# A change to a kernel

A Trainium2 kernel in Tile. Each change is traced through the code before it is run; then its result is given, and at the end why.

## The inputs

From the reference program:

~~~python
D_MODEL = 2048
BATCH = 1
SEQ = 512
DEPTH = 1
MIX_WIDTH = D_MODEL
CONV_WIDTH = MIX_WIDTH // 2
CONV_GROUP = 128
CONV_KSIZE = 3
HEAD_DIM = 128
N_HEADS = (MIX_WIDTH - CONV_WIDTH) // HEAD_DIM
N_KV = 2
GROUP_R = N_HEADS // N_KV
ATTN_WIDTH = N_HEADS * HEAD_DIM
KV_WIDTH = N_KV * HEAD_DIM
CMP_BLOCK = 32
CMP_STRIDE = 16
CMP_HIDDEN = 2 * HEAD_DIM
SEL_BLOCK = 64
SEL_TOP_N = 16
WINDOW = 512
Q_BLOCK = 128
ROPE_THETA = 10000.0
D_FF = -(-8 * D_MODEL // (3 * 256)) * 256
IN_WIDTH = 3 * CONV_WIDTH + ATTN_WIDTH + 6 * KV_WIDTH + 3 * N_HEADS
EPS = 1e-6
NEG_INF = -1e30
FORCE_BONUS = 1e4
kernel_name = 'hymba_conv_nsa_adaln_block'
_drawn_inputs = setup_inputs
def setup_inputs(seed: int = 0) -> dict:
    key = jax.random.key(seed)
    ks = jax.random.split(key, 24)
    f32 = jnp.float32
    L = DEPTH
    def nrm(k, shape, s):
        return jax.random.normal(k, shape, f32) * s
    def gain(k, shape):
        return 1.0 + 0.02 * jax.random.normal(k, shape, f32)
    return {
        'x': nrm(ks[0], (BATCH, SEQ, D_MODEL), 1.0),
        'c': nrm(ks[1], (BATCH, D_MODEL), 1.0),
        'positions': jnp.broadcast_to(jnp.arange(SEQ, dtype=jnp.int32), (BATCH, SEQ)),
        'ada_w': nrm(ks[2], (L, D_MODEL, 6 * D_MODEL), 0.5 * D_MODEL ** -0.5),
        'ada_b': nrm(ks[3], (L, 6 * D_MODEL), 0.01),
        'norm_mix': gain(ks[4], (L, D_MODEL)),
        'norm_ffn': gain(ks[5], (L, D_MODEL)),
        'w_in': nrm(ks[6], (L, D_MODEL, IN_WIDTH), D_MODEL ** -0.5),
        'conv_w': nrm(ks[7], (L, CONV_KSIZE, CONV_WIDTH), CONV_KSIZE ** -0.5),
        'cmp_pe_k': nrm(ks[8], (L, CMP_BLOCK, HEAD_DIM), 0.1),
        'cmp_k_w1': nrm(ks[9], (L, CMP_BLOCK, HEAD_DIM, CMP_HIDDEN), (CMP_BLOCK * HEAD_DIM) ** -0.5),
        'cmp_k_b1': nrm(ks[10], (L, CMP_HIDDEN), 0.01),
        'cmp_k_w2': nrm(ks[11], (L, CMP_HIDDEN, HEAD_DIM), CMP_HIDDEN ** -0.5),
        'cmp_pe_v': nrm(ks[12], (L, CMP_BLOCK, HEAD_DIM), 0.1),
        'cmp_v_w1': nrm(ks[13], (L, CMP_BLOCK, HEAD_DIM, CMP_HIDDEN), (CMP_BLOCK * HEAD_DIM) ** -0.5),
        'cmp_v_b1': nrm(ks[14], (L, CMP_HIDDEN), 0.01),
        'cmp_v_w2': nrm(ks[15], (L, CMP_HIDDEN, HEAD_DIM), CMP_HIDDEN ** -0.5),
        'q_norm': gain(ks[16], (L, HEAD_DIM)),
        'k_norm': gain(ks[17], (L, 3, HEAD_DIM)),
        'out_norm_conv': gain(ks[18], (L, CONV_WIDTH)),
        'out_norm_attn': gain(ks[19], (L, ATTN_WIDTH)),
        'w_out': nrm(ks[20], (L, MIX_WIDTH, D_MODEL), MIX_WIDTH ** -0.5),
        'ffn_w1': nrm(ks[21], (L, D_MODEL, D_FF), D_MODEL ** -0.5),
        'ffn_w3': nrm(ks[22], (L, D_MODEL, D_FF), D_MODEL ** -0.5),
        'ffn_w2': nrm(ks[23], (L, D_FF, D_MODEL), D_FF ** -0.5),
    }
def setup_inputs(seed=0):
    import zlib
    import numpy as np
    out = dict(_drawn_inputs(seed))
    spreads = {}
    factors = {'ada_b': 3.836,
     'norm_mix': 7.184,
     'norm_ffn': 8.0,
     'cmp_pe_k': 8.0,
     'cmp_k_b1': 8.0,
     'cmp_pe_v': 3.921,
     'cmp_v_b1': 64.0,
     'q_norm': 8.0,
     'k_norm': 8.0,
     'out_norm_conv': 24.874,
     'out_norm_attn': 24.633}
    for name, (base, spread) in spreads.items():
        noise = np.random.default_rng([zlib.crc32(name.encode()), seed]).standard_normal(out[name].shape)
        drawn = base * np.exp(spread * noise) if base else spread * noise
        out[name] = __import__('jax').numpy.asarray(drawn.astype(out[name].dtype))
    for name, factor in factors.items():
        out[name] = (out[name] * factor).astype(out[name].dtype)
    return out
~~~

## The kernel

This version passes the check below. Parts that the changes do not touch are left out, as marked.

~~~python
import itertools
from contextlib import ExitStack
import numpy as np
import concourse.bass as bass
import concourse.tile as tile
from concourse import mybir
from concourse._compat import with_exitstack
F32 = mybir.dt.float32
F32R = mybir.dt.float32r
I32 = mybir.dt.int32
AF = mybir.ActivationFunctionType
ALU = mybir.AluOpType
AX = mybir.AxisListType.X
PSUM = bass.MemoryType.PSUM
P = 128
D = 2048
S = 512
NT = S // P
KC = D // P
HD = 128
NH = 8
NKV = 2
R = NH // NKV
FF = 5632
IN_W = 5656
CMP_BLOCK = 32
CMP_STRIDE = 16
NC_ = (S - CMP_BLOCK) // CMP_STRIDE + 1
NP_ = NKV * NC_
EPS = 1e-6
# ... lines 31 to 37 stand in the diff
PI2_C = float(np.float32(2 * np.pi - PI2_A - PI2_B))
ROUND = 1.5 * 2.0 ** 23
PI_IN = 3.1415925
def shape_constants():
    q = np.arange(P)
    ident = np.eye(P, dtype=np.float32)
    causal = np.where(q[None, :] <= q[:, None], 0.0, NEG).astype(np.float32)
    t = np.arange(NT)[None, :, None] * P + q[:, None, None]
    end = np.arange(32)[None, None, :] * CMP_STRIDE + CMP_BLOCK - 1
    seen = (end <= t) & (np.arange(32)[None, None, :] < NC_)
    c01 = seen.astype(np.float32).reshape(P, NT * 32)
    cadd = np.where(seen, 0.0, NEG).astype(np.float32).reshape(P, NT * 32)
    half = np.arange(0, HD, 2, dtype=np.float32) / np.float32(HD)
# ... lines 51 to 57 stand in the diff
    nc = tc.nc
    w_in, ada_w, w_out = a["w_in"][0], a["ada_w"][0], a["w_out"][0]
    w1, w3, w2 = a["ffn_w1"][0], a["ffn_w3"][0], a["ffn_w2"][0]
    x = a["x"][0]
    def pool(name, bufs=1, stack=ctx, **kw):
        return stack.enter_context(tc.tile_pool(name=name, bufs=bufs, reuse_waits="tile", **kw))
    cp = pool("const")
    def rings(stack, raw, split):
        return (pool("raw", raw, stack=stack), pool("hi", split, stack=stack), pool("lo", split, stack=stack))
    latest = {}
    def note(what):
        latest[what] = nc.cur_bb.bb.instructions[-1]
# ... lines 70 to 74 left out
    def load_split(ring, src, ko, n, raw=None):
        m = ko * n
        if raw is None:
# ... lines 78 to 80 left out
        nc.scalar.copy(hi[:, :m], raw[:, :m])
# ... lines 82 to 85 left out
    def mm3(ps, lhs, rhs, first, last):
        nc.tensor.matmul(ps, lhs[0], rhs[1], start=first, stop=False)
        nc.tensor.matmul(ps, lhs[1], rhs[0], start=False, stop=False)
        nc.tensor.matmul(ps, lhs[0], rhs[0], start=False, stop=last)
    def weave(work, side, n):
        due = 0.0
        for _ in work:
            due += n
            while due >= 1:
                next(side, None)
                due -= 1
        for _ in side:
            pass
    def rows(w, k0, ko, c0, n):
        return w[k0 * P:(k0 + ko) * P, c0:c0 + n].rearrange("(k p) n -> p k n", p=P)
    def parts():
        hi = act.tile([P, S], F32R, tag="ahi", name="ahi")
        lo = act.tile([P, S], F32R, tag="alo", name="alo")
        return hi, lo
    def rsqrt(dst, ss, width):
        nc.scalar.activation(dst, ss, AF.Sqrt, scale=1.0 / width, bias=eps_t)
        nc.vector.reciprocal(dst, dst)
    ring = rings(ctx, 4, 3)
    accp = pool("acc", 1)
    xy = pool("xy", 4)
    act_ = ExitStack()
    act = pool("act", KC, stack=act_)
    def big():
        return xy.tile([P, D], F32, tag="xy", name="xy")
    st0 = ExitStack()
    sp = pool("start", 1, stack=st0)
    cT = cp.tile([P, KC], F32, name="cT")
    nc.sync.dma_start(cT, a["c"].rearrange("b (p k) -> p (b k)", p=P))
    nc.scalar.activation(cT, cT, AF.Silu)
    xts = []
    for i in range(NT):
        xt = big()
# ... lines 123 to 129 stand in the diff
    o = 2 * P + 2 * NT * 32
    inv, ones = const[:, o:o + HD // 2], const[:, o + HD // 2:o + HD // 2 + P]
    eps_t = cp.tile([P, 1], F32, name="eps_t")
    nc.vector.memset(eps_t, EPS)
    ROWS = {"norm_mix": KC, "norm_ffn": KC, "out_norm_conv": 8, "conv_w": 24, "out_norm_attn": 8}
    nrow = sum(ROWS.values())
    NB6 = 6 * KC
    cols = cp.tile([P, nrow], F32, name="cols")
    bcol = cp.tile([P, NB6], F32, name="bcol")
    gsc = cp.tile([P, 2, KC], F32, name="gsc")
    shf = cp.tile([P, 2, KC], F32, name="shf")
    gac = cp.tile([P, KC], F32, name="gac")
    gfc = cp.tile([P, KC], F32, name="gfc")
    gts = cp.tile([P, NT, 3 * NH], F32, name="gts")
    ada_v = ada_w.rearrange("(p k) n -> p k n", k=KC)
    def ada_steps(ring, width, c0, n, bias=False):
        acc = accp.tile([P, 512], F32, tag="acc0", name="acc0")[:, :n]
        step = min(width // n, KC)
        yield acc
        if bias:
            nc.gpsimd.memset(acc, 0.0)
            nc.sync.dma_start(acc[0:1, :], a["ada_b"][:, c0:c0 + n])
        for k0 in range(0, KC, step):
            raw = ring.tile([P, width], F32, tag="araw", name="araw")
            rv = raw[:, :step * n].rearrange("p (k n) -> p k n", k=step)
            nc.sync.dma_start(rv, ada_v[:, k0:k0 + step, c0:c0 + n])
            for k in range(k0, k0 + step):
                w, s = rv[:, k - k0, :], cT[:, k:k + 1]
                if k == 0 and not bias:
                    nc.vector.tensor_scalar(acc, w, s, None, op0=ALU.mult)
                else:
                    nc.vector.scalar_tensor_tensor(acc, w, s, acc, op0=ALU.mult, op1=ALU.add)
            yield
    def ada(*args, **kw):
        steps = ada_steps(*args, **kw)
        acc = next(steps)
        for _ in steps:
            pass
        return acc
    def column_sums(psum_tile, acc):
        ps = psum_tile()
        for c in range(4):
            cs = slice(c * P, (c + 1) * P)
            nc.tensor.transpose(ps[:, cs], acc[:, cs], ident)
        return ps.rearrange("p (c q) -> p c q", c=4)
    def ada_cols(psum_tile, acc, which, m, k0, n):
        ps = column_sums(psum_tile, acc)
        d = (gsc if m else shf)[:, which, k0:k0 + n]
        b0 = (which * 3 + m) * KC + k0
        nc.vector.reduce_sum(d, ps, axis=AX)
        nc.vector.tensor_add(d, d, bcol[:, b0:b0 + n])
        if m:
            g0 = at[("norm_mix", "norm_ffn")[which]] + k0
            nc.vector.scalar_tensor_tensor(d, d, 1.0, cols[:, g0:g0 + n], op0=ALU.add, op1=ALU.mult)
    spare = []
    def sums_stream():
        jobs = [(lambda acc, n=n: gate_cols(acc, n, 0, gac), 2 * D + n * 512) for n in range(4)]
        for j in range(8):
            m = 1 - j % 2
            jobs.append((lambda acc, m=m, j=j: ada_cols(main if j == 7 else aux, acc, 1, m, j // 2 * 4, 4), (3 + m) * D + j // 2 * 512))
        at_job, late = 0, None
        for e, (turn_, c0) in enumerate(jobs):
            acc = accp.tile([P, 512], F32, tag=f"acc{e % 2}", name=f"acc{e % 2}")
            for k in range(KC):
                w = spare[0]()
                with tc.issue_after(latest["load"]):
                    nc.sync.dma_start(w, ada_v[:, k, c0:c0 + 512])
                with tc.issue_after(latest["lo"]):
                    if k:
                        nc.vector.scalar_tensor_tensor(acc, w, cT[:, k:k + 1], acc, op0=ALU.mult, op1=ALU.add)
                    else:
# ... lines 201 to 206 stand in the diff
    def gate_steps(temp, lag):
        for n in range(4):
            acc = accp.tile([P, 512], F32, tag="acc0", name="acc0")
            for k in range(KC):
                w = temp() if k else acc
                with tc.issue_after(latest["load"]):
                    nc.sync.dma_start(w, ada_v[:, k, 5 * D + n * 512:5 * D + (n + 1) * 512])
                for _ in range(lag // 2):
                    yield
                with tc.issue_after(latest["hi"]):
                    nc.scalar.activation(w, w, AF.Copy, scale=cT[:, k:k + 1])
                if k:
                    nc.gpsimd.dma_start(acc, w, accum_op=ALU.add)
# ... lines 220 to 244 stand in the diff
        if k0 >= KC:
            return
# ... lines 247 to 273 stand in the diff
            ps = column_sums(aux, acc)
        d = mod[:, :, k0:k0 + STEP]
        b = bcol.rearrange("p (b k) -> p b k", k=KC)[:, 0:2, k0:k0 + STEP]
        nc.vector.reduce_sum(d, ps.rearrange("p (m c) q -> p m c q", m=2), axis=AX)
        nc.vector.scalar_tensor_tensor(d, d, 1.0, b, op0=ALU.mult, op1=ALU.add)
        g = cols[:, at["norm_mix"] + k0:at["norm_mix"] + k0 + STEP]
        nc.vector.scalar_tensor_tensor(d[:, 1, :], d[:, 1, :], 1.0, g, op0=ALU.add, op1=ALU.mult)
    first = start_steps(0)
    vrow = sp.tile([nrow, P], F32, name="vrow")
    brow = sp.tile([NB6, P], F32, name="brow")
    at, r0 = {}, 0
# ... lines 285 to 291 left out
    for dst, src, n in ((cols, vrow, nrow), (bcol, brow, NB6)):
        ps = aux()
        nc.tensor.transpose(ps[:, :n], src, ident[:n, :n])
        nc.vector.tensor_copy(dst, ps[:, :n])
    dgs = []
    for i in range(NT):
        xt = xts[i]
        ss = sp.tile([P, 1], F32, name=f"ss{i}")
        sh = sp.tile([P, 2], F32, name=f"sh{i}")
        for m in range(2):
            junk = sp.tile([P, D // 2], F32, tag="junk", name="junk")
            nc.scalar.activation(junk, xt[:, m * D // 2:(m + 1) * D // 2], AF.Square, accum_out=sh[:, m:m + 1])
        nc.vector.tensor_add(ss, sh[:, 0:1], sh[:, 1:2])
        rsqrt(ss, ss, D)
        dg = sp.tile([P, P], F32, name=f"dg{i}")
        nc.vector.tensor_scalar(dg, ident, ss, None, op0=ALU.mult)
        dgs.append(dg)
    for _ in range(4):
# ... lines 310 to 321 stand in the diff
    for k in range(KC):
        ps = aux()
        for i in range(NT):
            nc.tensor.matmul(ps[:, i * P:(i + 1) * P], xts[i][:, k * P:(k + 1) * P], dgs[i], start=True, stop=True)
        t = act.tile([P, S], F32, tag="alo", name="xnT")
        nc.scalar.copy(t, ps)
        xnT.append(t)
# ... lines 329 to 342 stand in the diff
            for k in range(k0, k0 + n):
                nc.scalar.activation((hT[k][0], hs[k - k0])[j], xnT[k], AF.Identity, scale=mod[:, 1, k:k + 1],
                                     bias=mod[:, 0, k:k + 1])
# ... lines 346 to 352 stand in the diff
                token += [(c0, dst, ends[ends.index(k0 + n) - 1], k, []) for k in range(ends[ends.index(k0 + n) - 1], k0 + n, 2)]
        later = iter(token)
        def split_next():
            for c0, _, _, k, to in itertools.islice(later, 1):
                to.append(start_split(k, c0, 512))
        for j in range(2):
            for c in range(4):
                cs = slice(c * P, (c + 1) * P)
                for kk in range(n):
                    hi, lo = hT[k0 + kk]
                    if j:
                        nc.tensor.matmul(ps_kv[c], w[0][:, kk, cs], lo, start=False, stop=k0 + kk == KC - 1)
                    else:
                        nc.tensor.matmul(ps_kv[c], w[1][:, kk, cs], hi, start=k0 + kk == 0, stop=False)
                        nc.tensor.matmul(ps_kv[c], w[0][:, kk, cs], hi, start=False, stop=False)
                if j or c % 2:
# ... lines 369 to 376 stand in the diff
            if ka < kb:
                continue
            ks = range(ka, k0 + n)
            ws = []
            for d0, _, _, _, to in token:
                if d0 == c0:
                    while not to:
                        split_next()
                    ws += to
            for i in range(NT):
                ps = aux()
                tok = slice(i * P, (i + 1) * P)
                for k in ks:
                    mm3(ps, [h[:, tok] for h in hT[k]], [t[:, k % 2, :] for t in ws[(k - ks[0]) // 2]],
                        k == ks[0], k == ks[-1])
                note("columns")
                if i == 1:
                    split_next()
                if k0 == 0:
                    nc.scalar.copy(dst[:, i, :], ps)
# ... lines 397 to 413 stand in the diff
    qT = [qp.tile([P, R, S], F32, name=f"qT{g}") for g in range(NKV)]
    kT = [[qp.tile([P, S], F32, name=f"kT{b}{g}") for g in range(NKV)] for b in range(2)]
    vv = [qp.tile([P, NT, NKV * HD], F32, name=f"vv{b}") for b in range(2)]
    v4 = [qp.tile([P, R * HD], F32, name=f"v4{g}") for g in range(NKV)]
    kcT = qp.tile([P, NKV * 32], F32, name="kcT")
    for g in range(NKV):
        nc.gpsimd.memset(v4[g], 0.0)
    nc.gpsimd.memset(kcT, 0.0)
    rp_ = ExitStack()
    rp = pool("rope", 1, stack=rp_, side="right")
    rt = pool("ropet", 1, stack=rp_, side="right")
# ... lines 425 to 429 left out
    ag = pool("angle", 1, stack=ag_, side="right")
# ... lines 431 to 434 left out
    ends = a["positions"][:, CMP_BLOCK - 1::CMP_STRIDE].rearrange("b n -> n b")
    for g in range(NKV):
        nc.sync.dma_start(posi[g * NC_:(g + 1) * NC_, NT:NT + 1], ends, allow_slow_non_contiguous=True)
# ... lines 438 to 441 left out
    for i in range(NT + 1):
        nc.vector.tensor_scalar(ang[:, 0, i, :], inv, pos[:, i:i + 1], None, op0=ALU.mult)
    nc.vector.tensor_scalar(kk_[:, 0], ang[:, 0], 1.0 / (2 * np.pi), 0.25, op0=ALU.mult, op1=ALU.add)
    nc.vector.tensor_scalar(kk_[:, 1], ang[:, 0], 1.0 / (2 * np.pi), None, op0=ALU.mult)
    nc.vector.tensor_scalar(kk_, kk_, ROUND, ROUND, op0=ALU.add, op1=ALU.subtract)
    nc.vector.tensor_copy(ang[:, 1], ang[:, 0])
    for part in (PI2_A, PI2_B, PI2_C):
        nc.vector.scalar_tensor_tensor(ang, kk_, -part, ang, op0=ALU.mult, op1=ALU.add)
    nc.vector.tensor_scalar(ang[:, 0], ang[:, 0], np.pi / 2, None, op0=ALU.add)
# ... lines 451 to 456 left out
    for name, m, t0, t1, n in (("q", 0, 0, NT, P), ("c", 1, NT, NT + 1, NP_), ("s", 2, 0, NT, P), ("w", 3, 0, NT, P)):
        f = SCALE if name == "q" else 1.0
        for h in range(2):
            d, e = slice(h * 64, h * 64 + 64), slice(64 - h * 64, 128 - h * 64)
            nt = t1 - t0
            gd = gains[:n, m, None, d].to_broadcast([n, nt, 64])
# ... lines 463 to 485 left out
    def take_q(g, i, ps):
        u = normed_rope(ps.rearrange("p (h d) -> p h d", h=R), R, "q", i)
        pt = aux()
# ... lines 489 to 491 left out
    def take_kv(b, i, src):
        nc.scalar.copy(vv[b][:, i, :], src[:, NKV * HD:])
        u = normed_rope(src[:, :NKV * HD].rearrange("p (g d) -> p g d", g=NKV), NKV, "sw"[b], i)
        pt = aux()
# ... lines 496 to 499 left out
    def token_block(w, c0, lhs, order, pst):
        for j in range(0, KC, 2):
            ws = load_split(ring, rows(w, order[j], 2, c0, 512), 2, 512)
            for i in range(NT):
                tok = slice(i * P, (i + 1) * P)
# ... lines 505 to 511 left out
    def compress():
# ... lines 513 to 517 left out
        for m in range(2):
            pt = aux()
# ... lines 520 to 543 left out
        for l in range(0, CMP_BLOCK, 4):
# ... lines 545 to 550 left out
            for ll in range(4):
                for m in range(2):
                    nc.tensor.matmul(ph[at_m[m], 0:256], bl[m][:, l % 8 + ll, :, :].rearrange("p g n -> p (g n)"),
                                     rvs[m][:, ll, :], start=l + ll == 0, stop=l + ll == CMP_BLOCK - 1,
                                     skip_group_check=True)
# ... lines 556 to 563 left out
        for h in range(2):
            pt = aux()
# ... lines 566 to 575 left out
        pt = aux()
# ... lines 577 to 601 left out
        for c0, take in ((CKW, lambda i, ps: take_kv(1, i, ps)), (CQ + 512, lambda i, ps: take_q(1, i, ps))):
# ... lines 603 to 613 left out
    for _ in range(2):
# ... lines 615 to 657 left out
        nc.vector.reduce_max(mx, sc, axis=AX)
        nc.vector.tensor_sub(sc, sc, mx[:, :, None].to_broadcast([P, R, 32]))
        nc.scalar.activation(sc, sc, AF.Exp)
        nc.vector.reduce_sum(mx, sc, axis=AX)
# ... lines 662 to 665 left out
    def cmp_turn(g, i, o):
        pt = aux()
# ... lines 668 to 683 left out
        return ap_.tile([P, S], F32, tag="pr", name="pr", bufs=6)
# ... lines 685 to 729 left out
    def head_turn(g, i, o):
        pt = aux()
# ... lines 732 to 735 left out
    def conv(c):
        pst = [main() for _ in range(3)]
        for k in range(0, KC, 2):
# ... lines 739 to 751 left out
            for b in (1, 2, 0):
                for kk in range(2):
                    s = slice((kk * 3 + b) * P, (kk * 3 + b + 1) * P)
                    mm3(pst[b], [hi[:, s], lo[:, s]], hT[k + kk], k + kk == 0, k + kk == KC - 1)
# ... lines 756 to 758 left out
        u, cc = both[:, 0:S], both[:, S:2 * S]
        nc.scalar.copy(cc, pst[1])
        nc.vector.tensor_mul(u, pst[2], cc)
        y = yv[0, c // 4][:, c % 4, :]
        nc.vector.tensor_scalar(y, u, cw(2), None, op0=ALU.mult)
        nc.vector.scalar_tensor_tensor(y[:, 1:], u[:, :S - 1], cw(1), y[:, 1:], op0=ALU.mult, op1=ALU.add)
        nc.vector.scalar_tensor_tensor(y[:, 2:], u[:, :S - 2], cw(0), y[:, 2:], op0=ALU.mult, op1=ALU.add)
        nc.vector.tensor_mul(y, y, pst[0])
        yield
        sq, rs = (cc, u) if c < 7 else [tp.tile([P, 512], F32, tag="t", name="t") for _ in range(2)]
        nc.scalar.activation(sq, y, AF.Square)
        ps = (main if c == 7 else aux)()
        nc.tensor.matmul(ps, ones, sq, start=True, stop=True)
        rsqrt(rs, ps, P)
        gain = cols[:, at["out_norm_conv"] + c:at["out_norm_conv"] + c + 1]
        nc.vector.scalar_tensor_tensor(y, y, gain, rs, op0=ALU.mult, op1=ALU.mult)
    wring = pool("aring", 4, stack=at_)
    early = itertools.cycle([yv[m, 1][:, c, :] for c in range(4) for m in range(2)])
    rest = []
    def convs():
        spare[:] = [lambda: next(early)]
        last = iter(())
        for c in range(8):
            if c == 4:
                spare[:] = [lambda: wring.tile([P, 512], F32, tag="araw", name="araw")]
            steps_ = conv(c)
            for k in range(KC // 2):
                next(steps_)
                if k in (0, 2):
                    next(last, None)
                for _ in range(2 + k % 2):
                    next(stream, None)
                yield
            last = steps_
        rest.append(last)
    weave(convs(), attention_steps(), 0.68)
# ... lines 795 to 808 stand in the diff
        def block(f, l):
            return w[f * P:(f + 1) * P, l * 1024:(l + 1) * 1024]
        def load_w(n, b, p, k):
            W[b, p, k] = new_w(n)
            nc.sync.dma_start(W[b, p, k], block(groups[b][1][k], 1 if p == 3 else 0))
        loads = {"t": t_loads, "w": [], **g_loads}
        for b, (top, _) in enumerate(groups):
# ... lines 816 to 822 stand in the diff
                while q in loads and begun[q] < len(loads[q]) and n < most:
                    m = begun[q]
                    if m >= room[q] and where[loads[q][m - room[q]][0]] > done:
                        break
                    loads[q][m][1](m)
                    begun[q] += 1
                    n += 1
        def w_split(i):
            b, p, k = steps[i]
            wt = W[b, 3 if p == 7 else p, k] if p in (3, 7, 2) else T[b, k]
            hi = ring[1].tile([P, 1024], F32R, tag="hi", name="whi")
            lo = ring[2].tile([P, 1024], F32R, tag="lo", name="wlo")
            nc.scalar.copy(hi, wt)
            note("o_hi")
            nc.vector.tensor_sub(lo, wt, hi.bitcast(F32))
            note("o_lo")
            split_w[i] = hi, lo
            top, low = groups[b][0][k], groups[b][1][k]
            more_ = {1: (top, 1), 5: (low, 1), 6: (low, 0), 3: (top, 1)}.get(p)
            if more_:
                nc.gpsimd.dma_start(wt, block(*more_), accum_op=ALU.add)
        def a_split(i):
            b, p, k = steps[i]
            g0, g1 = G0[b, k], G1[b, k]
            if p == 5:
                U[b, k] = sums.tile([P, HS], F32, tag="u", name="u")
                nc.vector.tensor_sub(U[b, k], g1[:, half[1]], g0[:, half[1]])
            elif p in (6, 3):
                src = (g0 if p == 6 else g1)[:, half[0]]
                nc.vector.scalar_tensor_tensor(U[b, k], U[b, k], -1.0, src, op0=ALU.mult, op1=ALU.subtract)
            elif p == 7:
                nc.vector.tensor_sub(g0[:, half[0]], g0[:, half[0]], g0[:, half[1]])
            src = {1: g0[:, half[0]], 7: g0[:, half[0]], 2: g1[:, half[0]], 4: g1[:, half[1]]}.get(p)
            if src is None:
                src = U[b, k]
            hi = parts_.tile([P, HS], F32R, tag="phi", name="phi")
            lo = parts_.tile([P, HS], F32R, tag="plo", name="plo")
            nc.scalar.copy(hi, src)
            nc.vector.tensor_sub(lo, src, hi.bitcast(F32))
            split_a[i] = hi, lo
        def multiply(i):
            b, p, k = steps[i]
            n_k = len(groups[b][0])
            chain = "x" if p in (1, 6, 7, 4) else "y"
            begins = p in (1, 5, 2) and k == 0
            ends_ = p in (4, 3, 2) and k == n_k - 1
# ... lines 869 to 881 stand in the diff
        for _ in range(4):
            start_loads(-1, 1, ("g0", "t", "g1"))
        for i in range(2):
            a_split(i)
            w_split(i)
        for i, (b, p, k) in enumerate(steps):
            chain = "x" if p in (1, 6, 7, 4) else "y"
            busy = [id(ps) for ps in banks.get(chain, ())]
            while reads and (k == 0 and any(id(r[3]) in busy for r in reads)):
                read(*reads.pop(0))
            if i + 2 < len(steps):
# ... lines 893 to 895 left out
            if reads:
                read(*reads.pop(0))
            multiply(i)
            hook(b, p, k)
        while reads:
            read(*reads.pop(0))
# ... lines 902 to 906 left out
    hst = ExitStack()
    hc1 = pool("hC1", 1, stack=hst, side="right")
    hC = {1: hc1.tile([P, HK, S], F32R, name="hC1")}
    wxp = pool("wraw", 3, stack=gst)
    xsp = pool("xsum", 5, stack=gst)
    pap = pool("parts", 6, stack=gst)
    tp = pool("tmp", 4, stack=gst)
    gap = pool("gact", 1, stack=gst)
    ga = gap.tile([P, D], F32, name="ga")
    tsp = pool("tsum", 6, stack=gst)
    wyp = pool("wraw2", 2, stack=gst)
    yst = ExitStack()
    yp = pool("y2", 1, stack=yst, side="right")
    y2 = yp.tile([P, NT, D], F32, name="y2")
# ... lines 921 to 952 left out
    def modulated(i, j, c, bank):
        if (i, j) not in A:
            A[i, j] = big().rearrange("p (k t) -> p k t", k=HK)
        for k in (c, c + 2):
            ps = bank()
            with tc.issue_after(latest["mm"]):
# ... lines 959 to 962 left out
            for e in range(2):
                f = j * HK + k + e
                nc.scalar.activation(A[i, j][:, k + e, :], ps[:, half[e]], AF.Identity, scale=gsc[:, 1, f:f + 1],
# ... lines 966 to 968 left out
    def o_read(b, p, e, ps):
        i, n = where_of(p, e)
        cs = slice(n * 512, (n + 1) * 512)
        y = y2[:, i, cs]
        if b and p == 4:
            t = tp.tile([P, 512], F32, tag="t", name="t")
            nc.vector.tensor_mul(t, ps, ga[:, cs])
            nc.vector.tensor_add(y, y, t)
            turns.append((i, n))
        elif b and p in LAST:
            nc.vector.tensor_add(y, ps, y)
            scales.append((i, n))
        elif not b and p in FIRST:
            nc.scalar.copy(y, ps)
# ... lines 983 to 985 left out
    def scaled():
        i, n = scales.pop(0)
        cs = slice(n * 512, (n + 1) * 512)
        nc.vector.tensor_mul(y2[:, i, cs], y2[:, i, cs], ga[:, cs])
        nc.gpsimd.dma_start(y2[:, i, cs], x[i * P:(i + 1) * P, cs], accum_op=ALU.add)
        turns.append((i, n))
    def o_hook(b, p, k):
        if (b, p, k) == (0, 1, 0):
            with tc.issue_after(latest["o_hi"]), tc.issue_after(latest["o_lo"]):
                next(rest[0])
        if (b, p, k) == (0, 1, 1):
            with tc.issue_after(latest["o_lo"]):
# ... lines 998 to 1005 stand in the diff
            if k == 0:
                for i in (2, 3):
                    for n in range(2):
                        cs = slice(n * 512, (n + 1) * 512)
                        nc.vector.tensor_mul(y2[:, i, cs], y2[:, i, cs], ga[:, cs])
                        nc.gpsimd.dma_start(y2[:, i, cs], x[i * P:(i + 1) * P, cs], accum_op=ALU.add)
            scaled()
            for _ in range((1, 2, 2, 3)[k]):
                x2_store(*turns.pop(0))
        if b and p == 4:
            if k == 0:
                row_norms(0)
            scaled()
            x2_store(*turns.pop(0))
            if k > 1:
                modulated(0, 0, 4 * k - 8, aux)
                split_half(0, 0, 4 * k - 8)
    products(w_out, o_groups, ((1, 5, 6, 3, 7, 2, 4), (1, 5, 6, 3, 2, 7, 4)), 1,
             lambda n: (ring[0] if n % 9 in (0, 2, 4, 6) else wxp if n % 9 < 6 else wyp).tile([P, 1024], F32, tag="raw", name="raw"), {"t": 6, "w": 9},
             oT_, [((b, 4, k), lambda n, b=b, k=k: load_ot(b, k)) for b in range(2) for k in range(4)],
             o0, o1, {}, pap, xsp, o_read, o_hook)
    gst.close()
    ust = ExitStack()
    hcp = pool("hC", 1, stack=ust)
    hC.update({p: hcp.tile([P, HK, S], F32R, name=f"hC{p}") for p in (2, 3, 4, 5)})
    for c in (0, 4):
        modulated(0, 1, c, aux)
        split_half(0, 1, c)
    A[1, 1] = big().rearrange("p (k t) -> p k t", k=HK)
    while turns:
        x2_store(*turns.pop(0))
# ... lines 1037 to 1061 left out
    def product(ps, wt, p, first, last):
# ... lines 1063 to 1065 left out
        for k in range(HK):
            nc.tensor.matmul(ps[:, HS:], wt[1][:, ks[k]], hC[p][:, k, 0:HS], start=False, stop=last and k == HK - 1,
                             skip_group_check=True)
# ... lines 1069 to 1114 left out
    def strassen_steps(u):
        o = {}
        h1, h2 = slice(0, HS), slice(HS, S)
        def add(to, x, y):
# ... lines 1119 to 1167 left out
    order, late = [], None
    for u in range(NU):
# ... lines 1170 to 1175 left out
        if late:
            order.append(late)
            late = None
        if u < PLAIN:
            order += new[2:]
        elif u == NU - 1:
            order += last_steps(new)[1]
        else:
            order += new[2:-1]
            late = new[-1]
    begun = set()
    def begin(u):
        if u < NU and u not in begun:
            begun.add(u)
            got = blocks(u)
            for s in order:
                if s["u"] == u:
                    s["o"]["b"] = got
    def prepare(n, what):
        if n >= len(order):
            return
        s = order[n]
        if what == "sum":
            begin(s["u"])
            s["sum"]()
# ... lines 1201 to 1203 left out
    lead = {id(t): 3 if t["p"] != 4 else 2 if t is order[-1] else 5 for t in order}
    for n in range(3):
        prepare(n, "sum")
    for n in range(2):
        prepare(n, "split")
    prepare(2, "split")
    for s in order[:3]:
        s["mm"](s, (0,))
    for j in range(2):
        for c in (0, 4):
            modulated(1, j, c, (aux, main)[c // 4])
            split_half(1, j, c)
    yst.close()
    hcp2 = pool("hC67", 1, stack=ust)
    hC.update({p: hcp2.tile([P, HK, S], F32R, name=f"hC{p}") for p in (6, 7)})
    dp = pool("up", 2, stack=ust)
# ... lines 1220 to 1225 stand in the diff
                prepare(m, "sum")
        if n + 5 < len(order):
            begin(order[n + 5]["u"])
        if n > 2:
            prepare(n + 2, "split")
        if n < 4 * PLAIN:
            h_sums(n)
        s["mm"](s, (1,) if n < 3 else (0, 1)) if n < 4 * PLAIN else s["mm"](s)
        if 0 < n < 3:
            prepare(n + 2, "split")
# ... lines 1236 to 1268 stand in the diff
    g_loads = {"g0": [((b, 7, k), lambda n, b=b, k=k: load_g(G0, 0, b, k)) for b, k in every_k],
               "g1": [((b, 4, k), lambda n, b=b, k=k: load_g(G1, 1, b, k)) for b, k in every_k]}
    def d_read(b, p, e, ps):
        i, n = where_of(p, e)
        cs = slice(n * 512, (n + 1) * 512)
        y = y2[:, i, cs]
        if b + 1 == len(GROUPS) and p in LAST:
            t = tp.tile([P, 512], F32, tag="t", name="t")
            if p == 4:
                nc.vector.tensor_mul(t, ps, gf[:, cs])
                nc.vector.tensor_add(y, y, t)
            else:
                nc.vector.tensor_add(t, ps, y)
                nc.vector.tensor_mul(y, t, gf[:, cs])
                nc.gpsimd.dma_start(y, xd[n][:, i, :], accum_op=ALU.add)
            nc.sync.dma_start(out[0, i * P:(i + 1) * P, cs], y)
        elif b == 0 and p in FIRST:
            nc.scalar.copy(y, ps)
# ... lines 1287 to 1294 stand in the diff
                    cs = slice(n * 512, (n + 1) * 512)
                    nc.vector.tensor_mul(y2[:, i, cs], y2[:, i, cs], gf[:, cs])
# ... lines 1297 to 1303 stand in the diff
def kernel(**inputs):
    import concourse.bacc as bacc
    from concourse.bass_utils import run_bass_kernel_spmd
    nc = bacc.Bacc("TRN2", target_bir_lowering=False, num_devices=1)
    arrays, args = {}, {}
    given = {name: np.ascontiguousarray(inputs[name]) for name in INS}
    given["shape_const"] = shape_constants()
    for name, v in given.items():
        arrays[f"in_{name}"] = v
        args[name] = nc.dram_tensor(f"in_{name}", v.shape, mybir.dt.from_np(v.dtype), kind="ExternalInput").ap()
    out = nc.dram_tensor("out_0", (1, S, D), F32, kind="ExternalOutput").ap()
# ... lines 1315 to 1318 left out
~~~

## The check

Each version is built for the chip and then run in the instruction-level simulator with its race detector on. The run must end, and the outputs must be finite and agree with the reference within bounds. A version can fail by a data race, a semaphore race, a deadlock, NaN or inf, wrong values, a read of memory that it has not written, or a refusal by the build. The simulator fills memory that was never written with NaN and refuses most reads of bytes that still belong to an earlier tile. Tile gives a tile its slot at its first write; tiles of one tag take their slots in the order in which the code first writes them, while other ready work may be reordered; a deadlock over slots is found when the kernel is built. The race detector takes semaphore waits and drains, with what follows from them, as order. Queue order serves between TensorE's matmuls and transposes, except in the row-tile case below; on another engine it does not order a compute instruction's write after an earlier compute instruction's read, whatever the distance. It also counts as data races, when nothing orders them, two engines on one PSUM bank and 32-partition quadrant, reads included; two matmuls from different row tiles of one tiling mode into one bank and quadrant; and two Pool instructions in which different Q7 cores both read or both write the same 16 partitions, the cores being counted from each operand's start partition. A wait on an engine's compute instruction covers its earlier compute instructions. Most reads of SBUF or PSUM bytes last written under another tensor's name are refused, padding included.

## Change 1, to the kernel above

~~~diff
--- before.py
+++ after.py
@@ -31,7 +31,7 @@
 NEG = -1e30
 SCALE = HD ** -0.5
 CQ, CKC, CVC, CKS, CKW = 3072, 4096, 4352, 4608, 5120
-CGL = IN_W - P
+CGL = IN_W - 32
 SIGN = (1, 1, -1, -1)
 PI2_A = 6.28125
 PI2_B = float(np.float32(np.floor((2 * np.pi - PI2_A) * 2.0 ** 20) / 2.0 ** 20))
@@ -51,7 +51,8 @@
     inv = (1.0 / (np.float32(10000.0) ** half)).astype(np.float32)
     inv = np.broadcast_to(inv, (P, HD // 2))
     ones = np.ones((P, P), np.float32)
-    return np.ascontiguousarray(np.concatenate([ident, causal, cadd, c01, inv, ones], axis=1), np.float32)
+    fold = np.tile(np.eye(32, dtype=np.float32), (4, 1))
+    return np.ascontiguousarray(np.concatenate([ident, causal, cadd, c01, inv, ones, fold], axis=1), np.float32)
 CONST_W = 2 * P + 2 * NT * 32 + HD // 2 + P
 @with_exitstack
 def block_kernel(ctx: ExitStack, tc: tile.TileContext, a: dict, out: bass.AP):
@@ -123,7 +124,9 @@
         nc.sync.dma_start(xt, x[i * P:(i + 1) * P, :])
         xts.append(xt)
     const = cp.tile([P, CONST_W], F32, name="const")
-    nc.sync.dma_start(const, a["shape_const"])
+    nc.sync.dma_start(const, a["shape_const"][:, :CONST_W])
+    fold = sp.tile([P, 32], F32, name="fold")
+    nc.sync.dma_start(fold, a["shape_const"][:, CONST_W:])
     ident, causal = const[:, 0:P], const[:, P:2 * P]
     cadd = const[:, 2 * P:2 * P + NT * 32].rearrange("p (i n) -> p i n", i=NT)
     c01 = const[:, 2 * P + NT * 32:2 * P + 2 * NT * 32].rearrange("p (i n) -> p i n", i=NT)
@@ -201,6 +204,8 @@
                         nc.vector.tensor_scalar(acc, w, cT[:, k:k + 1], None, op0=ALU.mult)
                 if late and k == 2:
                     late[0](late[1])
+                    if e == 4:
+                        gate_out(0, gac, aux, late[1])
                 yield
             late = turn_, acc
         late[0](late[1])
@@ -220,25 +225,31 @@
                 for _ in range(lag - lag // 2):
                     yield
             gate_cols(acc, n, 1, gfc)
+        gate_out(1, gfc, main, acc)
     def gate_cols(acc, n, which, to):
         ps = column_sums((aux, main)[which], acc)
         b0 = (which * 3 + 2) * KC + 4 * n
         d, b = to[:, 4 * n:4 * n + 4], bcol[:, b0:b0 + 4]
         nc.vector.tensor_reduce(d, ps, axis=AX, op=ALU.add, negate=SIGN[n] < 0)
         (nc.vector.tensor_add if SIGN[n] > 0 else nc.vector.tensor_sub)(d, d, b)
-    def gate_rows(row, col, tile_of, temp):
-        for n in range(4):
-            ps = tile_of()
-            for c in range(4):
-                dg = temp.tile([P, P], F32, tag="dg", name="dg", bufs=2)
-                nc.vector.tensor_scalar(dg, ident, col[:, 4 * n + c:4 * n + c + 1], None, op0=ALU.mult)
-                nc.tensor.matmul(ps[:, c * P:(c + 1) * P], ones, dg, start=True, stop=True)
-            nc.scalar.copy(row[:, n * 512:(n + 1) * 512], ps)
+    dram = ctx.enter_context(tc.tile_pool(name="spill", bufs=1, space=bass.MemoryType.DRAM))
+    grow = [dram.tile([1, D], F32, name=f"grow{n}") for n in range(2)]
+    def gate_out(which, col, psum_tile, acc):
+        ps = psum_tile()
+        nc.tensor.transpose(ps[:KC, :P], col, ident)
+        gt = acc[:KC, 0:P]
+        nc.vector.tensor_copy(gt, ps[:KC, :P])
+        nc.gpsimd.dma_start(grow[which].rearrange("o (k p) -> (o k) p", p=P), gt)
+    def gate_in(which, row):
+        nc.sync.dma_start(row, grow[which].to_broadcast([P, D]))
     pp = pool("ps", 4, space=PSUM)
     main = lambda: pp.tile([P, S], F32, tag="main", name="main")
     aux = lambda: pp.tile([P, S], F32, tag="aux", name="aux")
-    aring = pool("araw", 11, stack=st0)
-    STEP, SHARE = 2, 6
+    aring = pool("araw", 8, stack=st0)
+    STEP, SHARE = 2, 4
+    cz = sp.tile([P, KC, 32], F32, name="cz")
+    nc.gpsimd.memset(cz, 0.0)
+    nc.vector.tensor_copy(cz[:, :, 0:1], cT[:, :, None])
     mod = cp.tile([P, 2, KC], F32, name="mod")
     mix_v = ada_v[:, :, 0:2 * D].rearrange("p k (m n) -> p k m n", m=2)
     def start_steps(k0):
@@ -247,27 +258,29 @@
         n = STEP * P
         e = k0 // STEP % 2
         acc = accp.tile([P, 512], F32, tag=f"acc{e}", name=f"acc{e}")
-        if k0:
-            acc2 = sp.tile([P, 512], F32, tag="acc2", name="acc2", bufs=2)
-        by_act = range(SHARE if k0 else 0)
+        by_array = range(SHARE if k0 else 0)
+        raws, pr = [], aux() if k0 else None
         for ka in range(0, KC, 2):
             raw = aring.tile([P, 2, 512], F32, tag="araw", name="araw")
             for m in range(2):
                 nc.sync.dma_start(raw[:, :, m * n:(m + 1) * n], mix_v[:, ka:ka + 2, m, k0 * P:k0 * P + n])
             for k in range(ka, ka + 2):
                 w, s = raw[:, k - ka, :], cT[:, k:k + 1]
-                if k in by_act:
-                    to = acc if k == 0 else acc2 if k == 1 else w
-                    nc.scalar.activation(to, w, AF.Copy, scale=s)
-                    if to is w:
-                        nc.gpsimd.tensor_add(acc2, acc2, w)
+                if k in by_array:
+                    raws.append(w)
+                    if k % 4 < 3:
+                        continue
+                    with tc.issue_after(latest["columns"]):
+                        for j, v in enumerate(raws):
+                            nc.tensor.matmul(pr[32 * j:32 * j + 32, :], cz[:, k - 3 + j, :], v, start=k < 4,
+                                             stop=k + 1 == SHARE, skip_group_check=True)
+                    raws = []
                 elif k == 0:
                     nc.vector.tensor_scalar(acc, w, s, None, op0=ALU.mult)
                 else:
-                    nc.vector.scalar_tensor_tensor(acc, w, s, acc, op0=ALU.mult, op1=ALU.add)
+                    nc.vector.scalar_tensor_tensor(acc, w, s, pr if k == SHARE and k0 else acc, op0=ALU.mult, op1=ALU.add)
             yield
         if k0:
-            nc.gpsimd.tensor_add(acc, acc, acc2)
             yield
             yield
         with tc.issue_after(latest["columns"]):
@@ -310,12 +323,14 @@
         next(first)
     ENDS = ((CKS, (0, 2, 4, 8, 12, 16)), (CQ, (0, 2, 6, 10, 14, 16)))
     def start_load(k, c0, n):
-        if c0 in (CKC, CGL):
+        if c0 == CKC:
             return load(ring, rows(w_in, k, STEP, c0, n), STEP, n)
         raw = aring.tile([P, 2, 512], F32, tag="araw", name="araw")
         nc.sync.dma_start(raw, rows(w_in, k, STEP, c0, n))
         return raw.rearrange("p k n -> p (k n)")
-    loaded = {c0: start_load(0, c0, n) for c0, n in ((CKC, 512), (CGL, P), (CKS, 512), (CQ, 512))}
+    loaded = {c0: start_load(0, c0, 512) for c0 in (CKC, CKS, CQ)}
+    wg = sp.tile([P, KC, 32], F32, name="wg")
+    nc.sync.dma_start(wg, rows(w_in, 0, KC, CGL, 32))
     def start_split(k, c0, n):
         return load_split(ring, None, STEP, n, start_load(k, c0, n) if k else loaded[c0])
     xnT = []
@@ -329,14 +344,15 @@
     note("columns")
     ksv, q0 = [big().rearrange("p (i n) -> p i n", i=NT) for _ in range(2)]
     raw_kv = big().rearrange("p (m g n) -> p m g n", m=2, g=NKV)
-    hT = []
+    hT, hF = [], []
     ps_kv = [main() for _ in range(4)]
     ps_gl = aux()
     for _ in first:
         pass
     def start_columns(k0):
         n = STEP
-        hs = [sp.tile([P, S], F32, tag="h", name="h", bufs=2) for _ in range(n)]
+        hs = [sp.tile([P, S], F32, tag="h", name="h", bufs=4) for _ in range(n)]
+        hF.extend(hs)
         for k in range(k0, k0 + n):
             hT.append(parts())
         for j in range(2):
@@ -346,7 +362,6 @@
                 if j:
                     nc.vector.tensor_sub(hT[k][1], hs[k - k0], hT[k][0].bitcast(F32))
         w = start_split(k0, CKC, 512)
-        wg = start_split(k0, CGL, P)
         token = []
         for (c0, ends), dst in zip(ENDS, (ksv, q0)):
             if k0 + n in ends:
@@ -369,8 +384,11 @@
                     note("columns")
                     yield
             split_next()
-        for kk in range(n):
-            mm3(ps_gl, [t[:, kk, :] for t in wg], hT[k0 + kk], k0 + kk == 0, k0 + kk == KC - 1)
+        if k0 + n in (4, 8, 12, 16):
+            for j in range(4):
+                k = k0 + n - 4 + j
+                nc.tensor.matmul(ps_gl[32 * j:32 * j + 32, :], wg[:, k, :], hF.pop(0), start=k < 4, stop=k >= KC - 4,
+                                 skip_group_check=True)
         note("columns")
         yield
         for c0, dst, ka, kb, _ in token:
@@ -397,17 +415,19 @@
                 else:
                     nc.vector.tensor_add(dst[:, i, :], ps, dst[:, i, :])
                 yield
+    ahead = itertools.chain.from_iterable(start_steps(k) for k in range(STEP, KC, STEP))
     for k0 in range(0, KC, STEP):
-        weave(start_columns(k0), start_steps(k0 + STEP), 14 / (7 + 4 * sum(k0 + STEP in ends for _, ends in ENDS)))
+        n = 11 if k0 == 0 else 12 if k0 < 12 else 2
+        weave(start_columns(k0), itertools.islice(ahead, n), n / (7 + 4 * sum(k0 + STEP in ends for _, ends in ENDS)))
     for m in range(2):
         for g in range(NKV):
             (nc.vector.tensor_copy if g else nc.scalar.copy)(raw_kv[:, m, g, :], ps_kv[m * NKV + g])
-    gl = sp.tile([P, S], F32, tag="h", name="gl", bufs=2)
-    nc.scalar.activation(gl[96:P, :], ps_gl[96:P, :], AF.Sigmoid)
+    gl = sp.tile([P, S], F32, tag="h", name="gl", bufs=4)
+    nc.scalar.copy(gl, ps_gl)
     for i in range(NT):
         pt = aux()
-        nc.tensor.transpose(pt[:, 0:32], gl[96:P, i * P:(i + 1) * P], ident[96:P, 96:P])
-        nc.vector.tensor_copy(gts[:, i, :], pt[:, 8:32])
+        nc.tensor.matmul(pt[:, 0:32], gl[:, i * P:(i + 1) * P], fold, start=True, stop=True)
+        nc.scalar.activation(gts[:, i, :], pt[:, 8:32], AF.Sigmoid)
     st0.close()
     qk = ExitStack()
     qp = pool("qkv", 1, stack=qk)
@@ -795,14 +815,13 @@
     at_.close()
     qk.close()
     act_.close()
-    dram = ctx.enter_context(tc.tile_pool(name="spill", bufs=1, space=bass.MemoryType.DRAM))
     xd = [dram.tile([P, NT, 512], F32, name=f"xd{n}") for n in range(4)]
     gd = [dram.tile([P, S], F32, name=f"gd{f}") for f in range(FF // P)]
     HS, HK = S // 2, KC // 2
     half = [slice(0, HS), slice(HS, S)]
     BLOCK = {1: (0, 0), 2: (0, 0), 5: (1, 1), 7: (1, 1), 6: (0, 1), 3: (0, 1), 4: (1, 0)}
     FIRST, LAST = (1, 5, 6, 4), (2, 7, 3, 4)
-    def products(w, groups, order, flip, new_w, room, T, t_loads, G0, G1, g_loads, parts_, sums, read, hook):
+    def products(w, groups, order, flip, new_w, room, T, t_loads, G0, G1, g_loads, parts_, sums, read, hook, begun=None):
         steps = [(b, p, k) for b, (top, _) in enumerate(groups) for p in order[b] for k in range(len(top))]
         where = {s: i for i, s in enumerate(steps)}
         W, U, split_w, split_a, banks, reads = {}, {}, {}, {}, {}, []
@@ -816,7 +835,7 @@
             for p in (3, 2):
                 for k in range(len(top)):
                     loads["w"].append(((b, 7 if p == 3 else 2, k), lambda n, b=b, p=p, k=k: load_w(n, b, p, k)))
-        begun = {q: 0 for q in loads}
+        begun = {q: (begun or {}).get(q, 0) for q in loads}
         def start_loads(done, most, which=("g0", "t", "g1", "w")):
             for q in which:
                 n = 0
@@ -869,13 +888,19 @@
             if begins:
                 make = main if (chain == "x") == (b % 2 == flip) else aux
                 banks[chain] = [make() for _ in range(4)]
-            wt, at_k = split_w.pop(i), split_a.pop(i)
+            if i == len(steps) - 2:
+                return
+            at_once = (i - 1, i) if i == len(steps) - 1 else (i,)
             for e, ps in enumerate(banks[chain]):
                 tok = slice((e // 2) * P, (e // 2 + 1) * P)
                 cs = slice((e % 2) * 512, (e % 2 + 1) * 512)
-                for m, (l, r) in enumerate(((0, 1), (1, 0), (0, 0))):
-                    nc.tensor.matmul(ps, at_k[l][:, tok], wt[r][:, cs], start=begins and m == 0, stop=ends_ and m == 2,
-                                     skip_group_check=True)
+                for j in at_once:
+                    wt, at_k = split_w[j], split_a[j]
+                    for m, (l, r) in enumerate(((0, 1), (1, 0), (0, 0))):
+                        nc.tensor.matmul(ps, at_k[l][:, tok], wt[r][:, cs], start=begins and m == 0,
+                                         stop=ends_ and j == i and m == 2, skip_group_check=True)
+            for j in at_once:
+                del split_w[j], split_a[j]
             note("mm")
             if k == n_k - 1:
                 reads.extend((b, p, e, ps) for e, ps in enumerate(banks[chain]))
@@ -998,8 +1023,8 @@
                 next(stream, None)
         if (b, p, k) == (0, 7, 0):
             next(rest[0], None)
-        if (b, p, k) == (0, 7, 2):
-            gate_rows(ga, gac, main, tp)
+        if (b, p, k) == (0, 6, 0):
+            gate_in(0, ga)
         if b and p == 2:
             scaled()
         if b and p == 7:
@@ -1220,6 +1245,18 @@
     t2p = pool("t2", 1, stack=ust)
     gtp = pool("gate", 1, stack=ust)
     gate = gate_steps(lambda: gtp.tile([P, 512], F32, tag="graw", name="graw"), 4)
+    GROUPS, at0 = [], 0
+    for n in (6, 6, 5, 5):
+        GROUPS.append((range(at0, at0 + n), range(at0 + n, at0 + 2 * n)))
+        at0 += 2 * n
+    GM = 6
+    T, G0, G1 = {}, {}, {}
+    rings_g = {}
+    def load_g(to, j, b, k):
+        to[b, k] = rings_g[j].tile([P, S], F32, tag=f"g{j}", name=f"g{j}")
+        nc.sync.dma_start(to[b, k], gd[GROUPS[b][j][k]])
+    last_1 = max(n for n, s in enumerate(order) if s["p"] == 1)
+    early = 0
     for n, s in enumerate(order):
         for m in range(n + 5, n + 1, -1):
             if m < len(order) and lead[id(order[m])] == m - n:
@@ -1236,33 +1273,28 @@
         s["post"](s)
         if n >= 8 * PLAIN:
             next(gate, None)
+        if n == last_1:
+            hst.close()
+            rings_g[0] = pool("gtop", GM + 1, side="right")
+            for early in range(1, GM + 1):
+                load_g(G0, 0, 0, early - 1)
     for _ in gate:
         pass
     ust.close()
-    hst.close()
-    GROUPS, at0 = [], 0
-    for n in (6, 6, 5, 5):
-        GROUPS.append((range(at0, at0 + n), range(at0 + n, at0 + 2 * n)))
-        at0 += 2 * n
-    GM = 6
     pap = pool("parts", 6)
-    rgp = pool("graw", GM + 1)
+    rings_g[1] = pool("graw", GM + 1)
     xsp = pool("xsum", GM + 1)
     wxp = pool("wraw", 5)
     yp = pool("y2", 1)
     y2 = yp.tile([P, NT, D], F32, name="y2")
     gf = yp.tile([P, D], F32, name="gf")
     tp = pool("tmp2", 4)
-    T, G0, G1 = {}, {}, {}
     def load_t(b, k):
         pair = big()
         for e in range(min(2, len(GROUPS[b][0]) - k)):
             T[b, k + e] = pair[:, e * 1024:(e + 1) * 1024]
             f = GROUPS[b][0][k + e]
             nc.sync.dma_start(T[b, k + e], w2[f * P:(f + 1) * P, 0:1024])
-    def load_g(to, j, b, k):
-        to[b, k] = rgp.tile([P, S], F32, tag=f"g{j}", name=f"g{j}")
-        nc.sync.dma_start(to[b, k], gd[GROUPS[b][j][k]])
     every_k = [(b, k) for b, (top, _) in enumerate(GROUPS) for k in range(len(top))]
     t_loads = [((b, 4, min(k + 1, len(top) - 1)), lambda n, b=b, k=k: load_t(b, k))
                for b, (top, _) in enumerate(GROUPS) for k in range(0, len(top), 2)]
@@ -1287,8 +1319,8 @@
         else:
             nc.vector.tensor_add(y, ps, y)
     def d_hook(b, p, k):
-        if (b, p, k) == (0, 1, 1):
-            gate_rows(gf, gfc, aux, tp)
+        if (b, p, k) == (1, 1, 0):
+            gate_in(1, gf)
         if (b, p, k) == (len(GROUPS) - 1, 7, 0):
             for i in (2, 3):
                 for n in range(2):
@@ -1297,7 +1329,7 @@
                     nc.gpsimd.dma_start(y2[:, i, cs], xd[n][:, i, :], accum_op=ALU.add)
     products(w2, GROUPS, ((1, 5, 6, 3, 7, 2, 4),) * 4, 0,
              lambda n: (ring[0] if n % 9 in (0, 2, 4, 6) else wxp).tile([P, 1024], F32, tag="raw", name="raw"),
-             {"t": 4, "w": 9, "g0": GM + 1, "g1": GM + 1}, T, t_loads, G0, G1, g_loads, pap, xsp, d_read, d_hook)
+             {"t": 4, "w": 9, "g0": GM + 1, "g1": GM + 1}, T, t_loads, G0, G1, g_loads, pap, xsp, d_read, d_hook, {"g0": early})
 INS = ["x", "c", "positions", "ada_w", "ada_b", "norm_mix", "norm_ffn", "w_in", "conv_w", "cmp_pe_k", "cmp_k_w1",
        "cmp_k_b1", "cmp_k_w2", "cmp_pe_v", "cmp_v_w1", "cmp_v_b1", "cmp_v_w2", "q_norm", "k_norm", "out_norm_conv",
        "out_norm_attn", "w_out", "ffn_w1", "ffn_w3", "ffn_w2"]
~~~

### Trace

1. Hunks, in order.
- `CGL` = 5656−32 = 5624; `shape_const` gains `fold` [128,32], loaded to its own tile in `sp`.
- `sums_stream` at `e == 4` and the end of `gate_steps` call `gate_out`; `gate_rows` is replaced by `gate_out`/`gate_in` through DRAM tiles `grow`.
- `araw` 11→8 slots, `SHARE` 6→4, new `cz` [128,16,32].
- `start_steps`: k=0..3 go to TensorE, into `pr` (tag `aux`); `acc2` is gone.
- `wg` [128,16,32] loaded once; tag `h` 2→4 slots, list `hF`; `ps_gl` (tag `aux`) written by four column-tile matmuls per four k.
- `weave` draws from one chained iterator `ahead`.
- `gl` is a full copy of `ps_gl`, folded by a matmul, then Sigmoid.
- `products`: `begun` argument; the last two steps are multiplied together.
- `gate_in` in both hooks; `hst.close()` earlier; pool `gtop` with six early `g0` loads.

2. Gate logits. `wg` holds columns 5624..5655; the 24 gates are 5632..5655, offsets 8..31, matching `pt[:, 8:32]`. At `k0+n` = 4, 8, 12, 16, k runs 0-3, 4-7, 8-11, 12-15; quadrant j collects k ≡ j mod 4. `start=k < 4` opens each quadrant once. The Trainium skill, "PSUM — Partial Sum Buffer", says groups in different quadrants of one bank are independent. All use K=128, so one row tile. All 128 partitions are written before `nc.scalar.copy(gl, ps_gl)`. `fold[p, c]` = 1 for p mod 32 = c sums the quadrants, and Sigmoid follows the sum. Values hold.

3. Tag `h`, 4 slots. hs0, hs1 (k0=0) and hs2, hs3 (k0=2) are all read by the gate matmuls of k0=2, which free them before hs4 at k0=4 is needed. `gl` follows hs15. Four slots suffice exactly.

4. `pr` values. `cz` is zeroed on Pool, then column 0 gets `cT`. At k=3, j=0..3 write `pr[32j:32j+32]` with `cz[:, j, :]`, start and stop both true: row 32j holds the full partition sum of c·w for k=j, the other rows 0. At k=4, `acc = w*s + pr`, one PSUM input, all partitions written. `column_sums` later sums over partitions, so the total is unchanged.

5. Yield count. Each `start_steps(k0>0)` yields 8+2 = 10 times, the tail (`column_sums`, the writes of `mod`) running on the eleventh `next`, together with the first trip of the next generator. Cumulative draws: k0=0 11, k0=2 23, 35, 47, 59, k0=10 71, k0=12 73. Tail of generator g (g=1 is `start_steps(2)`) runs at draw 10g+1. `start_columns(2)` needs g=1 at draw 11 ≤ 11; k0=4 needs draw 21 ≤ 23; k0=14 needs g=7 at draw 71 ≤ 71, where the chain ends. `mod` is always traced before its readers. The tail creates `pr` of the next generator after `ps`, and writes them in that order too.

6. Slots of `aux`, 4. `ps_gl` is created before the loop but first written at k0=2, then holds one slot until the end. Each `pr` is freed by the k=4 Vector op; token `ps` tiles are freed by their copy or add. Does write order follow creation order? `pr = aux()` runs at draw 11, and its first write at draw 12; in between lie no other `aux` writes, since `start_columns(2)` begins with `ps_kv` work. At draw 21→22 and later, a token `ps` may be created and written between; slots go by first write, so this costs nothing. `pr` waits on Vector, whose earlier ops need loads, `hT`, weight splits and earlier PSUM tiles, all traced earlier.

7. Is a release ever traced after a write that needs it? `pr` is written in trip ka=2 and read in trip ka=4, one draw later. Between them at most one `work` step allocates one `ps`. Held: `ps_gl`, `pr`, one `ps`: 3 of 4. No cycle.

8. `araw`, 8 slots. The raw of ka=0 is held until the matmuls in the next draw. Other holders: `loaded[CKS]`, `loaded[CQ]` until their splits in k0=0, and token loads consumed at once by `load_split` (body partly left out). `first` ran four trips before `loaded`; each raw is freed by Vector. At most about four live; the ring turns.

9. `acc` tags. Generator g uses `acc{g%2}`; its first write (k=4) comes after the previous tail was traced. Nothing waits backward.

10. `issue_after(latest["columns"])` on the `pr` matmuls points at an earlier traced instruction; `note("columns")` after `if k0 + n in (4, …)` notes whichever instruction was last, possibly from the side stream, still earlier. No backward edge.

11. `gate_out(0, …)`. At `e == 4, k == 2`, `late` is job 3, so `gac` columns 12..15 have just been written, and 0..11 at e=1..3. `nc.tensor.transpose(ps[:KC, :P], col, ident)`: `col` [128,16] fp32, output [16,128]. `gt = acc[:KC, 0:P]` reuses job 3's `acc1`, after its transposes read it; Tile tracks that tile, and job 5's `acc1` waits for the Pool DMA. `grow` row k, element p = `gac[p, k]` = gate column 128k+p, as `gate_rows` laid out. `dram` and `grow` exist before the generator is first advanced.

12. `gate_in`. The source repeats with step 0, which the Trainium skill, "DMA: Bandwidth & Descriptors", allows for a source; it warns that a DMA reading an earlier DMA's bytes needs the completion wait. `grow` is a pool tile, so Tile supplies it. `gate_in(0, ga)` runs in `o_hook`, after the attention weave; e=4, k=2 is draw 67 of `stream`, and `convs` alone draws 8×20 = 160. `ga` is read only for b=1. `gate_out(1, …)` runs in a `next(gate, None)` of the loop over `order`, before `gate_in(1, gf)` at (1,1,0); `gf` is first read in group 3.

13. Merged last steps. The last two steps are (last, 4, n_k−2) and (last, 4, n_k−1); neither begins a chain, so `start` stays false. `hi`/`lo` rings have 3 slots: at i = len−3, split len−1 is traced while len−3 and len−2 are live, 3 slots, as before; len−3 is freed by its own multiply. `parts` has 6. The hook at len−2 in the first call runs `modulated` with `aux`, and the stale `latest["mm"]` is earlier. With b=1, flip=1, chain x uses `main`, so `aux` is free of it.

14. Early `hst.close()`. `hC[1]` is read by `product` with p=1; `last_1` is the last such step, and `h_sums(n)` runs only for n < 4·PLAIN. The step bodies are left out. `gtop` on the right takes 7×2 KiB = 14 KiB where `hC1` held 8×512×4 = 16 KiB; `yst` above it is already closed. `early` ends at 6, and `begun["g0"] = 6` skips `every_k[0:6]` = (0,0..5), the six loaded. `gd[0..5]` are the earliest features; their writes are left out. Room 7 matches the 7 slots.

15. Space at start: +`cz` 2 KiB, +`wg` 2 KiB, +`h` 4 KiB, −12 KiB `araw`, −4 KiB `acc2`: a net fall.

16. No fault appears in the printed lines. The riskiest new access is `load_g(G0, 0, 0, early - 1)` into the freed `hC1` bytes, closed by `hst.close()` following `last_1`; next, the `mod` reads, closed by the draw counts 11 and 71. Forecast: it should pass, with a slot deadlock the likeliest alternative.

Verdict before the run: it passes the check (chance of passing: 66 in 100).

### Result

The version passed the check. It also gave the right result on a Trainium2 chip.

## Why change 1 passed

A near version read memory that it had not written, or went out of bounds:

~~~text
RuntimeError: Attempt to read data for sbuf tensor mod_116 (id: 22) accessed memory that's uninitialized
~~~

From that version to this one:

~~~diff
--- before.py
+++ after.py
@@ -418,5 +418,5 @@
     ahead = itertools.chain.from_iterable(start_steps(k) for k in range(STEP, KC, STEP))
     for k0 in range(0, KC, STEP):
-        n = 10 if k0 in (0, 10) else 12 if k0 < 10 else 2
+        n = 11 if k0 == 0 else 12 if k0 < 12 else 2
         weave(start_columns(k0), itertools.islice(ahead, n), n / (7 + 4 * sum(k0 + STEP in ends for _, ends in ENDS)))
     for m in range(2):
~~~

The tightest place is the trace order of `mod`. Tile draws its dependencies from the order in which the code traces accesses, so a read traced before its write is not made to wait for it. The counts below come from the code.

Each `start_steps(k0)` with `k0 > 0` yields 8 + 2 = 10 times. Its tail, which writes `d = mod[:, :, k0:k0 + STEP]`, has no yield after it, so the tail of generator g = k0/2 runs at draw 10g+1 of `ahead`. `start_columns(k0)` reads `mod[:, 1, k:k + 1]` and `mod[:, 0, k:k + 1]` before its first yield.

`n = 11 if k0 == 0 else 12 if k0 < 12 else 2` allows running totals of 11, 23, 35, 47, 59, 71, 73 against needs of 11, 21, 31, 41, 51, 61, 71. All are met, the first exactly.

The near line `n = 10 if k0 in (0, 10) else 12 if k0 < 10 else 2` gives 10, 22, 34, 46, 58, 68, 70. It falls one short before `start_columns(2)` and again before `start_columns(14)`. The message reports an uninitialized read of `mod_116` and names no columns; likely k = 2, 3 in the Identity activation. That version on a chip: not run.

The trace in hindsight. Step 5 decided it: ten yields, tail at draw 10g+1, 11 ≤ 11 for `start_columns(2)`. Step 16 ranked the `mod` reads second, behind `load_g(G0, 0, 0, early - 1)`, though the `mod` count has no slack at its first need.

Steps 8, 13 and 14 rested on left-out lines (`load_split`, the split calls in `products`, the step bodies, the `gd` writes), and "about four live" in step 8 was an estimate. The pass settles the slot-deadlock doubt of steps 6 to 8 and 13, the early `hst.close()` and the early `g0` loads. The chip run also gave right values.

To carry over. When a change re-paces interleaved generators with `itertools.islice` counts, count the yields, remembering that code after the last yield runs one draw later. Check for every trip that the running total reaches the producer's write before the consumer's read is traced.
